# A change to a kernel

A Trainium2 kernel in raw Bass for eight cores. Each change is traced through the code before it is run; then its result is given, and at the end why.

## The inputs

From the reference program:

~~~python
D_MODEL = 1024
BATCH = 1
SEQ = 16384
DEPTH = 1
DEC_BATCH = 2
DEC_SEQ = 8192
PAST_LEN = 128
N_GROUPS = 3
WINDOWS = (128, 512, 2048)
DILATIONS = (1, 4, 16)
HEADS_PER_GROUP = 8
HEAD_DIM = 64
ATTN_WIDTH = HEADS_PER_GROUP * HEAD_DIM
QKV_WIDTH = N_GROUPS * ATTN_WIDTH
CONV_WIDTH = 512
CONV_K = 3
N_BRANCH = 2
IN_WIDTH = 3 * QKV_WIDTH + ATTN_WIDTH + 4 * CONV_WIDTH + N_BRANCH * D_MODEL
RMS_EPS = 1e-6
NEG_BIG = -1e30
kernel_name = "hybrid_dilated_attn_shortconv_encoder"
def setup_inputs(seed: int = 0) -> dict:
    key = jax.random.key(seed)
    ks = jax.random.split(key, 10)
    f32 = jnp.float32
    x_prompt = jax.random.normal(ks[0], (BATCH, SEQ, D_MODEL), f32)
    x_sample = jax.random.normal(ks[1], (DEC_BATCH, DEC_SEQ, D_MODEL), f32)
    norm_g = 1.0 + 0.02 * jax.random.normal(ks[2], (DEPTH, D_MODEL), f32)
    w_in = jax.random.normal(ks[3], (DEPTH, D_MODEL, IN_WIDTH), f32) * D_MODEL ** -0.5
    b_gate = 0.01 * jax.random.normal(ks[4], (DEPTH, N_BRANCH * D_MODEL), f32)
    conv_w = jax.random.normal(ks[5], (DEPTH, CONV_K, CONV_WIDTH), f32) * CONV_K ** -0.5
    w_attn_out = jax.random.normal(ks[6], (DEPTH, ATTN_WIDTH, D_MODEL), f32) * ATTN_WIDTH ** -0.5
    w_conv_out = jax.random.normal(ks[7], (DEPTH, CONV_WIDTH, D_MODEL), f32) * CONV_WIDTH ** -0.5
    w_o = jax.random.normal(ks[8], (DEPTH, D_MODEL, D_MODEL), f32) * D_MODEL ** -0.5
    final_g = 1.0 + 0.02 * jax.random.normal(ks[9], (D_MODEL,), f32)
    return {"x_prompt": x_prompt, "x_sample": x_sample, "norm_g": norm_g, "w_in": w_in,
            "b_gate": b_gate, "conv_w": conv_w, "w_attn_out": w_attn_out,
            "w_conv_out": w_conv_out, "w_o": w_o, "final_g": final_g}
~~~

## The kernel

This version passes the check below. Parts that the changes do not touch are left out, as marked.

~~~python
import contextlib
import numpy as np
import ml_dtypes
import concourse.bass as bass
import concourse.mybir as mybir
from concourse.bass_utils import run_bass_kernel_spmd
F32 = mybir.dt.float32
BF16 = mybir.dt.bfloat16
AF = mybir.ActivationFunctionType
ALU = mybir.AluOpType
NCORES = 8
D = 1024
INW = 9216
TOK_CORE = 4096
NOWN = 2048
XROWS = 6144
OWN0 = 1024
EPS = 1e-6
DIL = (1, 4, 16)
KTN = (17, 20, 32)
KOV = (1, 4, 16)
VB_T = 192
NT = XROWS // 128
WT = XROWS
X_BYTES = 84224
C_Q, C_K, C_V, C_ZA, C_HC, C_GB, C_GC, C_ZB, C_G = 0, 1536, 3072, 4608, 5120, 5632, 6144, 6656, 7168
CF_HB, CF_CW, CF_FL, CF_BG, CF_MH = 0, 16, 28, 32, 48
def _slopes():
    n = 24
    s = 2.0 ** (-8.0 * np.arange(1, n + 1) / n)
    return s.astype(np.float32).reshape(3, 8)
# ... lines 32 to 35 left out
    for t, base in enumerate((-64, 64)):
# ... lines 37 to 43 left out
def _patterns():
    idx = np.arange(128)
    p = np.zeros((128, 2, 64), np.float32)
    p[:, 0, :] = (idx < 64)[:, None]
    p[:, 1, :] = (idx >= 64)[:, None]
    return p.astype(ml_dtypes.bfloat16).reshape(128, 128)
class View:
    def __init__(self, ap2d):
        self.t = ap2d.tensor
        self.off = ap2d.offset
        self.ps = ap2d.ap[0][0]
        self.base = ap2d
    def ap(self, col, dims, p0=0, npart=128):
        return bass.AP(self.t, self.off + p0 * self.ps + col, [[self.ps, npart]] + [list(d) for d in dims])
    def cols(self, c0, n, p0=0, npart=128):
        return self.ap(c0, [[1, n]], p0, npart)
class Signal:
    def __init__(self, name, step=1):
        self.name, self.step = name, step
        self.total, self.sent, self.at = 0, 0, {}
        self.h = None
    def plan(self, key):
        self.total += self.step
        self.at[key] = self.total
    def done(self, ins, key):
        self.sent += self.step
        assert self.at[key] == self.sent, (self.name, key)
        ins.then_inc(self.h, self.step)
class Lane:
    def __init__(self, eng, own=None):
        self.e, self.own = eng, own
        self.met, self.held, self.n = {}, None, 0
    def wait_ge(self, sig, value):
        if value <= self.met.get(sig.name, 0):
            return
        self.met[sig.name] = value
        if self.held is not None:
            self.e.wait_ge(*self.held)
        self.held = (sig.h, value)
    def do(self, ins):
        if self.held is not None:
            ins._wait_ge(*self.held)
            self.held = None
        return ins
    def start(self):
        if self.held is not None:
            self.e.wait_ge(*self.held)
            self.held = None
        return self.e
    def keep(self, ins):
        self.do(ins).then_inc(self.own.h, 1)
        self.n += 1
    def wait_kept(self):
        self.wait_ge(self.own, self.n)
TILES = [8, 9, 10, 11, 7] + list(range(12, 41)) + list(range(0, 7)) + list(range(41, 48))
UNITS = [(hp, h, g) for hp in range(4) for h in range(2) for g in (2, 1, 0)]
CONV = [(sc, ct, c) for sc in range(4) for ct in range(4) for c in (2 * sc, 2 * sc + 1)]
WBLOCKS = []
for _hp in range(4):
    for _h in range(2):
# ... lines 104 to 107 left out
for _dt in range(4):
    WBLOCKS.append(C_G + _dt * 128)
    WBLOCKS.append(C_G + 1024 + _dt * 128)
def block_of(u, what):
    hp, h, g = UNITS[u]
    return (hp * 2 + h) * 10 + (9 if what == "za" else 3 * (2 - g) + "qkv".index(what))
def stage_a():
    out = []
    ev = []
    for i in range(9, NT):
        for sk, rank, kind in ((0, 0, "load"), (3, 1, "stat"), (3.7, 2, "norm"), (5.3, 3, "tr"), (5.4, 4, "ht")):
            ev.append((i + sk, -rank, i, kind))
    ev.sort()
    pos = 0
    out += [("load", 0), ("cw", 0, 0), ("consts",)]
    out += [("load", i) for i in range(1, 5)]
    out += [("stat", 0), ("stat", 1), ("norm", 0), ("tr", 0), ("stat", 2), ("cw", 0, 1)]
    out += [("norm", 1), ("tr", 1), ("ht", 0), ("stat", 3), ("cw", 0, 2)]
    out += [("norm", 2), ("tr", 2), ("ht", 1), ("stat", 4), ("cw", 0, 3)]
    out += [("norm", 3), ("tr", 3), ("ht", 2), ("norm", 4), ("ht", 3)]
    out += [("load", i) for i in range(5, 9)]
    for i in range(5, 8):
        out += [("stat", i), ("norm", i)]
    out += [("cw", 1, j) for j in range(4)]
    for k in range(32):
        out.append(("conv1", k))
        if k == 0:
            out += [("tr", 4), ("ht", 4)]
        out.append(("conv2", k))
        if k == 0:
            out += [("stat", 8), ("norm", 8)]
            out += [("cw", ct, j) for ct in (2, 3) for j in range(4)]
            for i in range(5, 9):
                out += [("tr", i), ("ht", i)]
        else:
            out.append(("store", k - 1))
            while pos < len(ev) and ev[pos][0] <= 21.5 + (k - 7) * 1.3:
                out.append((ev[pos][3], ev[pos][2]))
                pos += 1
        if k == 25:
            out += [("w", b) for b in range(3)]
        if k == 27:
            out += [("w", 3)]
    out.append(("store", 31))
    out += [(e[3], e[2]) for e in ev[pos:]]
    return out
def pieces(u):
    hp, h, g = UNITS[u]
    nload = KOV[g] if h else 0
    out = [("ustart", u)] + [("q", u, c) for c in range(4)]
    if g == 0:
        out += [("k", u, 128 * h + 512 * c, 512) for c in range(4)]
        if not h:
            out.append(("k", u, 2048, 128))
    else:
        out += [("k", u, 512 * c, 512) for c in range(nload // 4, KTN[g] // 4)]
    out += [("v", u, t0, min(4, KTN[g] - t0)) for t0 in range(nload, KTN[g], 4)]
    if not h:
        out.append(("save", u))
    return out
def stage_b():
    out = []
    taken, issued = [0], [4]
    def ahead(n):
        while issued[0] < min(taken[0] + n, len(WBLOCKS)):
            out.append(("w", issued[0]))
            issued[0] += 1
    def take(u):
        taken[0] += 4 if UNITS[u][2] == 0 else 3
    ahead(4)
    take(0)
    out.append(("etab", 0))
    out.extend(pieces(0))
    fin, late = [], []
    for u, (hp, h, g) in enumerate(UNITS):
        last = u + 1 == len(UNITS)
        if h == 1 and g == 2 and hp < 3:
            out.append(("etab", hp + 1))
        if last:
            ahead(7)
            nxt = []
        else:
            ahead(4)
            take(u + 1)
            nxt = pieces(u + 1)
        def values(i, u=u, g=g):
            out.append(("av", u, i))
            if g == 0 and i % 2 == 1:
                fin.append(("fin1", u, i // 2))
                fin.append(("fin2", u, i // 2))
        done = 0
        for i in range(8):
            out.append(("s", u, i))
            if fin:
                out.append(fin.pop(0))
            if i == 0 and late:
                late.pop()()
                if last:
                    out += [("cw1",), ("chunk", 0)]
            if g == 2:
                if i == 2:
                    values(0)
                    values(1)
                elif i > 2:
                    values(i - 1)
            elif i >= 1:
                values(i - 1)
            upto = len(nxt) * (i + 1) // 8
            out += nxt[done:upto]
            done = upto
        late.append(lambda values=values: values(7))
    late.pop()()
    out += fin
    ahead(8)
    return out
def stage_c():
    out = [("cw2",), ("chunk", 1), ("x3", 0), ("x3", 1)]
    mm = [0]
    def tick(b0):
        i = mm[0]
        out.append(("out", i, b0))
        mm[0] += 1
        if i:
            out.append(("fin", i - 1))
        if i + 2 < 32:
            out.append(("x3", i + 2))
    for c in range(8):
        for dt in range(8):
            out += [("gate", c, dt, 0), ("gate", c, dt, 1), ("br", c, dt, 0), ("br", c, dt, 1), ("merge", c, dt)]
            if c > 0 and dt % 2 == 1:
                tick(6)
        if c + 2 < 8:
            out.append(("chunk", c + 2))
    for k in range(4):
        tick((6, 0, 2, 4)[k])
    out.append(("fin", 31))
    return out
STAGE_A, STAGE_B, STAGE_C = stage_a(), stage_b(), stage_c()
class Signals:
    def __init__(self):
        self.made = []
        def S(name, step=1):
            self.made.append(Signal(name, step))
            return self.made[-1]
        self.tr = S("s_tr")
        self.cp = S("s_convproj")
        self.pj = S("s_proj")
        self.sc = S("s_scores")
        self.ov = S("s_values")
        self.gt = S("s_gateproj")
        self.br = S("s_branch")
        self.wo = S("s_outproj")
        self.sq = S("s_square")
        self.hta = S("s_hT_act")
        self.hc = S("s_hc")
        self.sz = S("s_silu")
        self.ea = S("s_edge_act")
# ... lines 265 to 270 left out
        self.sq2 = S("s_square_out")
        self.cst = S("s_consts")
        self.nm = S("s_norm")
        self.htd = S("s_hT_dve")
        self.u = S("s_u")
        self.gz = S("s_gz")
        self.ed = S("s_edge_dve")
        self.gcs = S("s_gcs")
        self.one = S("s_ones")
# ... lines 280 to 289 left out
        self.rstd2 = S("s_rstd_out")
        self.act_own, self.dve_own, self.pool_own = S("s_act_own"), S("s_dve_own"), S("s_pool_own")
        many = lambda name, n: [S("%s%d" % (name, i), 16) for i in range(n)]
        self.d_xa, self.d_w, self.d_cw = many("d_xa", 6), many("d_w", 8), many("d_cw", 8)
        self.d_c, self.d_c2, self.d_gb, self.d_fg = S("d_c", 16), S("d_c2", 16), S("d_gb", 16), S("d_fg", 16)
        self.d_gcs, self.d_e = many("d_gcs", 2), many("d_e", 2)
        self.d_kl, self.d_vl, self.d_ks, self.d_vs = many("d_kl", 2), many("d_vl", 2), many("d_ks", 3), many("d_vs", 3)
# ... lines 297 to 300 left out
        self.count()
    def count(self):
        self.hT = {}
        self.conv_use, self.piece_use, self.merge_use = [], [], []
        self.step_of = {}
        self.last_piece = {}
        for st in STAGE_A + STAGE_B + STAGE_C:
            kind, a = st[0], st[1:]
            if kind == "load":
                self.d_xa[a[0] % 6].plan(a[0])
            elif kind == "consts":
                self.cst.plan("half")
                self.cst.plan("patt")
                for s in (self.d_c, self.d_c2, self.d_gb):
                    s.plan(0)
            elif kind == "cw":
                n = 4 * a[0] + a[1]
# ... lines 318 to 320 left out
                self.rstd.plan(a[0])
            elif kind == "norm":
                self.nm.plan(a[0])
            elif kind == "tr":
                self.tr.plan(a[0])
            elif kind == "ht":
                sig = self.htd if (a[0] < 9 and a[0] % 2) else self.hta
                sig.plan(a[0])
                self.hT[TILES[a[0]]] = (sig, sig.at[a[0]])
            elif kind == "conv1":
                k = a[0]
                for what in ("hc", "gc", "zb"):
                    self.cp.plan((k, what))
                    self.conv_use.append((k, what))
                self.hc.plan(k)
                self.u.plan(k)
                self.sz.plan(k)
            elif kind == "conv2":
                k = a[0]
                sc, ct, c = CONV[k]
                self.cp.plan((k, "gb"))
                self.conv_use.append((k, "gb"))
                self.gz.plan(k)
                if c in (0, 7):
                    self.cp.plan((k, "edge"))
                    self.conv_use.append((k, "edge"))
                    self.ea.plan(k)
                    self.ed.plan(k)
                self.gcs.plan(k)
# ... lines 350 to 426 left out
        self.s_no = {key: n for n, key in enumerate(self.sc.at)}
        self.s_keys = list(self.sc.at)
        self.piece_no = {key: n for n, key in enumerate(self.piece_use)}
        self.conv_no = {key: n for n, key in enumerate(self.conv_use)}
        self.merge_no = {key: n for n, key in enumerate(self.merge_use)}
        self.fin_keys = list(self.gst.at)
    def conv_read(self, use):
        k, what = use
        sig = {"hc": self.hc, "gc": self.u, "zb": self.sz, "gb": self.gz, "edge": self.ed}[what]
        return sig, sig.at[k]
    def piece_read(self, use):
        if use[0] == "v":
            return self.vb, self.vb.at[use]
        if use[0] == "za":
            return self.thz, self.thz.at[use[1:]]
        return self.qk, self.qk.at[use]
    def merge_read(self, use):
        sig = self.tg if use[0] == "gate" else self.sg
        return sig, sig.at[use[1:]]
def build_program():
    nc = bass.Bass("TRN2", target_bir_lowering=False)
    xw = nc.dram_tensor("xw", [XROWS, D], F32, kind="ExternalInput")
    w_in = nc.dram_tensor("w_in", [INW, D], F32, kind="ExternalInput")
    w_ao = nc.dram_tensor("w_ao", [512, D], F32, kind="ExternalInput")
    w_co = nc.dram_tensor("w_co", [512, D], F32, kind="ExternalInput")
    w_o = nc.dram_tensor("w_o", [D, D], F32, kind="ExternalInput")
    gvec = nc.dram_tensor("gvec", [D], F32, kind="ExternalInput")
    fgvec = nc.dram_tensor("fgvec", [D], F32, kind="ExternalInput")
    cfp_d = nc.dram_tensor("cfp", [128, 32], F32, kind="ExternalInput")
    cbf_d = nc.dram_tensor("cbf", [128, 256], BF16, kind="ExternalInput")
    et_d = nc.dram_tensor("etab", [24 * 128, 256], BF16, kind="ExternalInput")
    y_d = nc.dram_tensor("y", [TOK_CORE, D], F32, kind="ExternalOutput")
    ga_d = nc.dram_tensor("ga_s", [4 * 128, TOK_CORE], BF16)
    gc_d = nc.dram_tensor("gc_s", [4 * 128, TOK_CORE], BF16)
    k_d = [nc.dram_tensor("k_s%d" % g, [128, KOV[g] * 128], BF16) for g in range(3)]
    v_d = [nc.dram_tensor("v_s%d" % g, [128, KOV[g] * VB_T], BF16) for g in range(3)]
    S = Signals()
    with contextlib.ExitStack() as es:
        def sb(name, shape, dt):
            return es.enter_context(nc.sbuf_tensor(name, shape, dt))
        hnT_t = sb("hnT", [128, 8 * WT], BF16)
# ... lines 468 to 470 left out
        cf_t = sb("cf", [128, 64], F32)
        stat_t = sb("stat", [128, 32], F32)
        cbf_t = sb("cbfs", [128, 256], BF16)
        patt_t = sb("patt", [128, 128], BF16)
        ps_t = es.enter_context(nc.psum_tensor("ps", [128, 4096], F32))
        for s in S.made:
            s.h = es.enter_context(nc.semaphore(s.name))
        hnT, wbf, etv, cf, stat = View(hnT_t[:]), View(wbf_t[:]), View(et_t[:]), View(cf_t[:]), View(stat_t[:])
        patc, patt, ident = View(cbf_t[:, 0:128]), View(patt_t[:]), View(cbf_t[:, 128:256])
        def xb(boff, nbytes, dt):
            a = X_t[:, boff // 2:(boff + nbytes) // 2]
            return View(a.bitcast(F32) if dt == F32 else a)
        def bank(b, nb=1):
            return View(ps_t[:, 512 * b:512 * (b + nb)])
        def bank_bf(b):
            return View(ps_t[:, 512 * b:512 * (b + 1)].bitcast(BF16))
        xa = [xb(4096 * i, 4096, F32) for i in range(6)]
        cw = [View(wbf_t[:, i * 1024:(i + 1) * 1024]) for i in range(8)] + [xb(24576 + 2048 * i, 2048, BF16) for i in range(8)]
        U_ = [xb(40960 + 2064 * i, 2064, F32) for i in range(4)]
        GZ_ = [xb(49216 + 2056 * i, 2056, F32) for i in range(4)]
# ... lines 491 to 494 left out
        gb = xb(70912, 4096, F32)
        xn_ = [xb(75008 + 2048 * i, 2048, BF16) for i in range(4)]
# ... lines 497 to 507 left out
        GA_ = [xb(16384, 4096, BF16), xb(40960, 4096, BF16)]
        GC_ = [xb(20480, 4096, BF16), xb(45056, 4096, BF16)]
# ... lines 510 to 515 left out
        def mrg(m, dt):
            return hnT.cols(dt * WT + m * 512, 512)
        def conv_cols(k):
            sc, ct, c = CONV[k]
            a0 = 1 if c == 0 else 0
            return ct, c, a0, (513 - a0 if c == 7 else 512 - a0)
        def tiles_of(g, quad, bi):
            if g == 0:
                return 4 * quad + bi, 4 * quad + bi + 1
            if g == 1:
                return 4 * bi + quad, 4 * (bi + 1) + quad
            return 4 * quad + bi, 16 + 4 * quad + bi
        def k_start(g, h):
            return OWN0 + NOWN * h - 64 * DIL[g]
# ... lines 530 to 535 left out
        def unit_ready(u):
            p = [x for x in pieces(u) if x[0] in "qkv"]
            return [x for x in p if x[0] != "v"][-1], [x for x in p if x[0] == "v"][-1]
        def scores_bank(n):
            return 2
        SA_LAST = {b: S.conv_read([u for n, u in enumerate(S.conv_use) if (n + 1) % 6 == b][-1]) for b in range(6)}
        PB_RING = (1, 4, 5, 0)
        PB_LAST = {b: S.piece_read([u for n, u in enumerate(S.piece_use) if PB_RING[n % 4] == b][-1]) for b in PB_RING}
        LAST_U = len(UNITS) - 1
        def sync_program(e):
            sp = Lane(e)
            for st in STAGE_A + STAGE_B + STAGE_C:
                kind, a = st[0], st[1:]
                if kind == "load":
                    i = a[0]
                    if i >= 6:
                        sp.wait_ge(S.nm, S.nm.at[i - 6])
                    S.d_xa[i % 6].done(sp.start().dma_start(
                        out=xa[i % 6].base, in_=bass.AP(xw, TILES[i] * 128 * D, [[D, 128], [1, D]])), i)
                elif kind == "consts":
                    S.d_c.done(e.dma_start(out=cbf_t[:], in_=cbf_d.ap()), 0)
                    S.d_c2.done(e.dma_start(out=cf.cols(CF_CW, 32), in_=cfp_d.ap()), 0)
                    S.d_gb.done(e.dma_start(out=gb.base, in_=bass.AP(gvec, 0, [[0, 128], [1, D]])), 0)
                elif kind == "store":
                    k = a[0]
                    ct, c, a0, n = conv_cols(k)
# ... lines 562 to 654 left out
        def gpsimd_program(e):
            po = Lane(e, S.pool_own)
            nstat = [0]
            def weights(sig, key, dst, col):
                sig.done(po.start().dma_start(out=dst, in_=bass.AP(w_in, col * D, [[D, 128], [1, D]])), key)
            def inverse_rms(sum_sig, key, out_sig):
                c0 = 3 * (nstat[0] % 8)
                nstat[0] += 1
                po.wait_ge(sum_sig, sum_sig.at[key])
                po.keep(e.tensor_scalar(out=stat.cols(c0 + 1, 1), in0=stat.cols(c0, 1), scalar1=1.0 / D,
                                        scalar2=EPS, op0=ALU.mult, op1=ALU.add))
                po.wait_ge(S.cst, S.cst.at["half"])
                po.wait_kept()
                out_sig.done(po.do(e.tensor_tensor(out=stat.cols(c0 + 2, 1), in0=stat.cols(c0 + 1, 1),
                                                   in1=cf.cols(CF_MH, 1), op=ALU.pow)), key)
            for st in STAGE_A + STAGE_B + STAGE_C:
                kind, a = st[0], st[1:]
                if kind == "cw":
                    ct, j = a
                    n = 4 * ct + j
                    if n == 1:
                        po.wait_ge(S.d_xa[3], 16)
                    weights(S.d_w[n] if n < 8 else S.d_cw[n - 8], ("cw", n), cw[n].base,
                            (C_HC, C_GC, C_ZB, C_GB)[j] + ct * 128)
                elif kind == "stat":
# ... lines 680 to 704 left out
        def tensor_program(e):
            pe = Lane(e)
            def wait_tokens(t0, n):
                for sig in (S.hta, S.htd):
                    need = [S.hT[t][1] for t in range(t0 // 128, (t0 + n - 1) // 128 + 1) if S.hT[t][0] is sig]
                    if need:
                        pe.wait_ge(sig, max(need))
            def project(bk, w, t0, n, c0=0):
                for kt in range(8):
                    ins = pe.do(e.matmul(bank(bk).cols(c0, n), lhsT=w.cols(kt * 128, 128), rhs=hnT.cols(kt * WT + t0, n),
                                         start=(kt == 0), stop=(kt == 7)))
                return ins
            def conv_bank(use):
                n = S.conv_no[use]
                if n >= 6:
                    sig, v = S.conv_read(S.conv_use[n - 6])
                    pe.wait_ge(sig, v)
                return (n + 1) % 6
            def piece_bank(use):
                n = S.piece_no[use]
                b = PB_RING[n % 4]
                sig, v = S.piece_read(S.piece_use[n - 4]) if n >= 4 else SA_LAST[b]
                pe.wait_ge(sig, v)
                return b
# ... lines 729 to 739 left out
            def piece_weights(b):
                pe.wait_ge(S.d_w[b % 8], S.d_w[b % 8].at[b])
                return View(wbf_t[:, (b % 8) * 1024:(b % 8 + 1) * 1024])
            def transposes(i):
                bk = 6 + i % 2
                if i == 0:
                    pe.wait_ge(S.d_c, 16)
                if i >= 2:
                    pe.wait_ge(*S.hT[TILES[i - 2]])
                pe.wait_ge(S.nm, S.nm.at[i])
                for kt in range(8):
                    ins = pe.do(e.transpose(out=bank_bf(bk).cols(kt * 128, 128), in_=xn_[i % 4].cols(kt * 128, 128),
                                            identity=ident.base))
                S.tr.done(ins, i)
            for st in STAGE_A:
                kind, a = st[0], st[1:]
                if kind == "tr":
                    transposes(a[0])
                elif kind in ("conv1", "conv2"):
                    k = a[0]
                    sc, ct, c = CONV[k]
                    s = OWN0 + 512 * c
                    for j, what in ((0, "hc"), (1, "gc"), (2, "zb")) if kind == "conv1" else ((3, "gb"),):
                        n = 4 * ct + j
                        wait_tokens(s, 512)
                        sig = S.d_w[n] if n < 8 else S.d_cw[n - 8]
                        pe.wait_ge(sig, sig.at["cw", n])
                        b = conv_bank((k, what))
                        S.cp.done(project(b, cw[n], s, 512), (k, what))
                    if kind == "conv2" and c in (0, 7):
                        tok = OWN0 - 1 if c == 0 else OWN0 + TOK_CORE
                        wait_tokens(tok, 1)
                        b = conv_bank((k, "edge"))
                        project(b, cw[4 * ct], tok, 1, 0)
                        S.cp.done(project(b, cw[4 * ct + 1], tok, 1, 1), (k, "edge"))
            for st in STAGE_B:
# ... lines 776 to 826 left out
                elif kind == "av":
# ... lines 828 to 837 left out
                    if n >= 2:
                        key = S.av_keys[n - 2]
                        sig = S.oa if UNITS[key[0]][2] == 2 else S.oacc
                        pe.wait_ge(sig, sig.at[key])
                    else:
                        pe.wait_ge(*S.hT[TILES[46 + n]])
                    pe.wait_ge(S.mk, S.mk.at[u, i, 1])
                    prv = pr_[S.s_no[a] % 3]
                    for hh in range(2):
# ... lines 847 to 906 left out
        def scalar_program(e):
            ac = Lane(e, S.act_own)
            nstat = [0]
            def square_sum(src, out, sig, key):
                c0 = 3 * (nstat[0] % 8)
                nstat[0] += 1
                sig.done(ac.do(e.activation(out=out, in_=src, func=AF.Square, accum_out=stat.cols(c0, 1))), key)
            def copy(out, in_):
                return ac.do(e.activation(out=out, in_=in_, func=AF.Copy))
            for st in STAGE_A:
                kind, a = st[0], st[1:]
                if kind == "stat":
                    i = a[0]
                    if i >= 4:
                        ac.wait_ge(S.tr, S.tr.at[i - 4])
                    ac.wait_ge(S.d_xa[i % 6], S.d_xa[i % 6].at[i])
                    square_sum(xa[i % 6].base, xn_[i % 4].base, S.sq, i)
                elif kind == "ht" and not (a[0] < 9 and a[0] % 2):
                    i = a[0]
                    ac.wait_ge(S.tr, S.tr.at[i])
                    S.hta.done(copy(hnT.ap(TILES[i] * 128, [[WT, 8], [1, 128]]),
                                    bank_bf(6 + i % 2).ap(0, [[128, 8], [1, 128]])), i)
                elif kind == "conv1":
                    k = a[0]
                    hcs, sz = hcs_[k % 2], sz_[k % 2]
                    bh = (S.conv_no[k, "hc"] + 1) % 6
                    bz = (S.conv_no[k, "zb"] + 1) % 6
                    if k >= 2:
                        ac.wait_ge(S.gz, S.gz.at[k - 2])
                        if k - 2 in S.ed.at:
                            ac.wait_ge(S.ed, S.ed.at[k - 2])
                    ac.wait_ge(S.cp, S.cp.at[k, "hc"])
                    S.hc.done(copy(hcs.base, bank(bh).cols(0, 512)), k)
                    ac.wait_ge(S.cp, S.cp.at[k, "zb"])
                    S.sz.done(ac.do(e.activation(out=sz.base, in_=bank(bz).cols(0, 512), func=AF.Silu)), k)
                elif kind == "conv2":
                    k = a[0]
                    hcs = hcs_[k % 2]
                    if CONV[k][2] in (0, 7):
                        be = (S.conv_no[k, "edge"] + 1) % 6
                        ac.wait_ge(S.u, S.u.at[k])
                        ac.wait_ge(S.cp, S.cp.at[k, "edge"])
                        S.ea.done(copy(hcs.cols(0, 1), bank(be).cols(0, 1)), k)
            for st in STAGE_B:
# ... lines 951 to 1025 left out
        def vector_program(e):
# ... lines 1027 to 1029 left out
            def inverse_rms_col():
                c0 = 3 * (nstat[0] % 8)
                nstat[0] += 1
                return stat.cols(c0 + 2, 1)
            for st in STAGE_A:
                kind, a = st[0], st[1:]
                if kind == "consts":
                    S.cst.done(dv.do(e.memset(cf.cols(CF_MH, 1), -0.5)), "half")
                    dv.wait_ge(S.d_c2, 16)
                    dv.keep(e.tensor_scalar(out=cf.cols(CF_HB, 16), in0=cf.cols(CF_BG, 16), scalar1=0.5,
                                            scalar2=None, op0=ALU.mult))
                    dv.wait_ge(S.d_c, 16)
                    for k in range(2):
                        ins = dv.do(e.tensor_scalar(out=patt.cols(64 * k, 64), in0=patc.cols(64 * k, 64),
# ... lines 1044 to 1046 left out
                elif kind == "norm":
                    i = a[0]
                    if i == 0:
                        dv.wait_ge(S.d_gb, 16)
                    dv.wait_ge(S.rstd, S.rstd.at[i])
                    S.nm.done(dv.do(e.scalar_tensor_tensor(out=xn_[i % 4].base, in0=xa[i % 6].base, scalar=inverse_rms_col(),
                                                           in1=gb.base, op0=ALU.mult, op1=ALU.mult)), i)
                elif kind == "ht" and a[0] < 9 and a[0] % 2:
                    i = a[0]
                    dv.wait_ge(S.tr, S.tr.at[i])
                    S.htd.done(dv.do(e.tensor_copy(out=hnT.ap(TILES[i] * 128, [[WT, 8], [1, 128]]),
                                                   in_=bank_bf(6 + i % 2).ap(0, [[128, 8], [1, 128]]))), i)
                elif kind == "conv1":
                    k = a[0]
                    U, hcs = U_[CONV[k][1]], hcs_[k % 2]
                    bg = (S.conv_no[k, "gc"] + 1) % 6
                    dv.wait_kept()
                    dv.wait_ge(S.hc, S.hc.at[k])
                    dv.wait_ge(S.cp, S.cp.at[k, "gc"])
                    S.u.done(dv.do(e.tensor_tensor(out=U.cols(2, 512), in0=bank(bg).cols(0, 512), in1=hcs.base,
                                                   op=ALU.mult)), k)
                elif kind == "conv2":
                    k = a[0]
                    ct, c, a0, n = conv_cols(k)
                    U, GZ, hcs, sz, gcs = U_[ct], GZ_[ct], hcs_[k % 2], sz_[k % 2], gcs_[k % 2]
                    bb = (S.conv_no[k, "gb"] + 1) % 6
                    dv.wait_ge(S.sz, S.sz.at[k])
                    dv.wait_ge(S.cp, S.cp.at[k, "gb"])
                    S.gz.done(dv.do(e.tensor_tensor(out=GZ.cols(1, 512), in0=bank(bb).cols(0, 512), in1=sz.base,
                                                    op=ALU.mult)), k)
                    if c in (0, 7):
                        be = (S.conv_no[k, "edge"] + 1) % 6
                        dv.wait_ge(S.ea, S.ea.at[k])
                        S.ed.done(dv.do(e.tensor_tensor(out=U.cols(1 if c == 0 else 514, 1), in0=bank(be).cols(1, 1),
                                                        in1=hcs.cols(0, 1), op=ALU.mult)), k)
                        dv.wait_ge(S.ed, S.ed.at[k])
                    cw0, cw1, cw2 = (cf.cols(CF_CW + ct * 3 + j, 1) for j in range(3))
                    cav = ca.cols(0, n)
# ... lines 1085 to 1221 left out
_CACHE = {}
# ... lines 1223 to 1248 left out
    bg = np.asarray(b_gate, np.float32)[0].reshape(16, 128).T
    cw = np.asarray(conv_w, np.float32)[0].reshape(3, 4, 128).transpose(2, 1, 0).reshape(128, 12)
    cbf = np.ascontiguousarray(np.concatenate([_CACHE["pat"], _CACHE["idn"]], axis=1))
    in_maps = []
    for (sid, t0, S) in lay:
# ... lines 1254 to 1272 left out
~~~

## The check

Each version is built for the chip and then run in the instruction-level simulator with its race detector on. The run must end, and the outputs must be finite and agree with the reference within bounds. A version can fail by a data race, a semaphore race, a deadlock, NaN or inf, wrong values, a read of memory that it has not written, or a refusal by the build. The simulator fills memory that was never written with NaN and refuses most reads of bytes that still belong to an earlier tile.

## Change 1, to the kernel above

~~~diff
--- before.py
+++ after.py
@@ -97,7 +97,9 @@
         self.wait_ge(self.own, self.n)
 TILES = [8, 9, 10, 11, 7] + list(range(12, 41)) + list(range(0, 7)) + list(range(41, 48))
 UNITS = [(hp, h, g) for hp in range(4) for h in range(2) for g in (2, 1, 0)]
-CONV = [(sc, ct, c) for sc in range(4) for ct in range(4) for c in (2 * sc, 2 * sc + 1)]
+CONV = [(0, 0, 0), (0, 1, 0), (0, 0, 1), (0, 1, 1), (0, 2, 0), (0, 3, 0), (0, 2, 1), (0, 3, 1)]
+CONV += [(sc, ct, c) for sc in range(1, 4) for ct in range(4) for c in (2 * sc, 2 * sc + 1)]
+ROLES = ("hc", "gc", "zb", "gb")
 WBLOCKS = []
 for _hp in range(4):
     for _h in range(2):
@@ -112,44 +114,34 @@
     hp, h, g = UNITS[u]
     return (hp * 2 + h) * 10 + (9 if what == "za" else 3 * (2 - g) + "qkv".index(what))
 def stage_a():
-    out = []
-    ev = []
-    for i in range(9, NT):
-        for sk, rank, kind in ((0, 0, "load"), (3, 1, "stat"), (3.7, 2, "norm"), (5.3, 3, "tr"), (5.4, 4, "ht")):
-            ev.append((i + sk, -rank, i, kind))
-    ev.sort()
-    pos = 0
-    out += [("load", 0), ("cw", 0, 0), ("consts",)]
-    out += [("load", i) for i in range(1, 5)]
-    out += [("stat", 0), ("stat", 1), ("norm", 0), ("tr", 0), ("stat", 2), ("cw", 0, 1)]
-    out += [("norm", 1), ("tr", 1), ("ht", 0), ("stat", 3), ("cw", 0, 2)]
-    out += [("norm", 2), ("tr", 2), ("ht", 1), ("stat", 4), ("cw", 0, 3)]
-    out += [("norm", 3), ("tr", 3), ("ht", 2), ("norm", 4), ("ht", 3)]
-    out += [("load", i) for i in range(5, 9)]
-    for i in range(5, 8):
-        out += [("stat", i), ("norm", i)]
-    out += [("cw", 1, j) for j in range(4)]
-    for k in range(32):
+    out = [("load", 0), ("gain",), ("load", 1), ("load", 2), ("load", 3), ("load", 4), ("consts",)]
+    for i in range(5):
+        out += [("stat", i), ("cw", 0, i) if i < 4 else ("cw", 1, 0), ("norm", i), ("hT", i)]
+        if i == 2:
+            out += [("load", 5), ("load", 6)]
+    out += [("load", i) for i in range(7, 14)]
+    out += [("cw", 1, 1), ("conv1", 0), ("stat", 5), ("stat", 6), ("cw", 1, 2), ("cw", 1, 3), ("norm", 5), ("hT", 5),
+            ("norm", 6), ("hT", 6), ("conv2", 0), ("store", 0)]
+    out += [("stat", 7), ("stat", 8), ("norm", 7), ("hT", 7), ("conv1", 1), ("norm", 8), ("hT", 8), ("load", 14)]
+    out += [("cw", ct, j) for ct in (2, 3) for j in range(4)]
+    out += [("conv2", 1), ("store", 1)]
+    stat, norm = 9, 9
+    for k in range(2, 32):
         out.append(("conv1", k))
-        if k == 0:
-            out += [("tr", 4), ("ht", 4)]
-        out.append(("conv2", k))
-        if k == 0:
-            out += [("stat", 8), ("norm", 8)]
-            out += [("cw", ct, j) for ct in (2, 3) for j in range(4)]
-            for i in range(5, 9):
-                out += [("tr", i), ("ht", i)]
-        else:
-            out.append(("store", k - 1))
-            while pos < len(ev) and ev[pos][0] <= 21.5 + (k - 7) * 1.3:
-                out.append((ev[pos][3], ev[pos][2]))
-                pos += 1
+        while stat < NT and 2 + (stat - 10) / 1.35 <= k:
+            out.append(("stat", stat))
+            stat += 1
+        out += [("conv2", k), ("store", k)]
+        while norm < NT and 2 + (norm - 9) / 1.35 <= k:
+            out += [("norm", norm), ("hT", norm)]
+            if norm + 6 < NT:
+                out.append(("load", norm + 6))
+            norm += 1
         if k == 25:
             out += [("w", b) for b in range(3)]
         if k == 27:
             out += [("w", 3)]
-    out.append(("store", 31))
-    out += [(e[3], e[2]) for e in ev[pos:]]
+    assert stat == NT and norm == NT
     return out
 def pieces(u):
     hp, h, g = UNITS[u]
@@ -243,13 +235,14 @@
     out.append(("fin", 31))
     return out
 STAGE_A, STAGE_B, STAGE_C = stage_a(), stage_b(), stage_c()
+def x_slot(i):
+    return i if i < 8 else 8 + i % 6
 class Signals:
     def __init__(self):
         self.made = []
         def S(name, step=1):
             self.made.append(Signal(name, step))
             return self.made[-1]
-        self.tr = S("s_tr")
         self.cp = S("s_convproj")
         self.pj = S("s_proj")
         self.sc = S("s_scores")
@@ -258,7 +251,6 @@
         self.br = S("s_branch")
         self.wo = S("s_outproj")
         self.sq = S("s_square")
-        self.hta = S("s_hT_act")
         self.hc = S("s_hc")
         self.sz = S("s_silu")
         self.ea = S("s_edge_act")
@@ -271,7 +263,6 @@
         self.sq2 = S("s_square_out")
         self.cst = S("s_consts")
         self.nm = S("s_norm")
-        self.htd = S("s_hT_dve")
         self.u = S("s_u")
         self.gz = S("s_gz")
         self.ed = S("s_edge_dve")
@@ -290,7 +281,8 @@
         self.rstd2 = S("s_rstd_out")
         self.act_own, self.dve_own, self.pool_own = S("s_act_own"), S("s_dve_own"), S("s_pool_own")
         many = lambda name, n: [S("%s%d" % (name, i), 16) for i in range(n)]
-        self.d_xa, self.d_w, self.d_cw = many("d_xa", 6), many("d_w", 8), many("d_cw", 8)
+        self.d_xa, self.d_w, self.d_cw = many("d_xa", 14), many("d_w", 8), many("d_cw", 8)
+        self.d_hT = many("d_hT", 4)
         self.d_c, self.d_c2, self.d_gb, self.d_fg = S("d_c", 16), S("d_c2", 16), S("d_gb", 16), S("d_fg", 16)
         self.d_gcs, self.d_e = many("d_gcs", 2), many("d_e", 2)
         self.d_kl, self.d_vl, self.d_ks, self.d_vs = many("d_kl", 2), many("d_vl", 2), many("d_ks", 3), many("d_vs", 3)
@@ -301,17 +293,18 @@
         self.count()
     def count(self):
         self.hT = {}
-        self.conv_use, self.piece_use, self.merge_use = [], [], []
+        self.piece_use, self.merge_use = [], []
         self.step_of = {}
         self.last_piece = {}
         for st in STAGE_A + STAGE_B + STAGE_C:
             kind, a = st[0], st[1:]
             if kind == "load":
-                self.d_xa[a[0] % 6].plan(a[0])
+                self.d_xa[x_slot(a[0])].plan(a[0])
+            elif kind == "gain":
+                self.d_gb.plan(0)
             elif kind == "consts":
-                self.cst.plan("half")
                 self.cst.plan("patt")
-                for s in (self.d_c, self.d_c2, self.d_gb):
+                for s in (self.d_c, self.d_c2):
                     s.plan(0)
             elif kind == "cw":
                 n = 4 * a[0] + a[1]
@@ -321,17 +314,14 @@
                 self.rstd.plan(a[0])
             elif kind == "norm":
                 self.nm.plan(a[0])
-            elif kind == "tr":
-                self.tr.plan(a[0])
-            elif kind == "ht":
-                sig = self.htd if (a[0] < 9 and a[0] % 2) else self.hta
+            elif kind == "hT":
+                sig = self.d_hT[a[0] % 4]
                 sig.plan(a[0])
                 self.hT[TILES[a[0]]] = (sig, sig.at[a[0]])
             elif kind == "conv1":
                 k = a[0]
                 for what in ("hc", "gc", "zb"):
                     self.cp.plan((k, what))
-                    self.conv_use.append((k, what))
                 self.hc.plan(k)
                 self.u.plan(k)
                 self.sz.plan(k)
@@ -339,11 +329,9 @@
                 k = a[0]
                 sc, ct, c = CONV[k]
                 self.cp.plan((k, "gb"))
-                self.conv_use.append((k, "gb"))
                 self.gz.plan(k)
                 if c in (0, 7):
                     self.cp.plan((k, "edge"))
-                    self.conv_use.append((k, "edge"))
                     self.ea.plan(k)
                     self.ed.plan(k)
                 self.gcs.plan(k)
@@ -427,11 +415,9 @@
         self.s_no = {key: n for n, key in enumerate(self.sc.at)}
         self.s_keys = list(self.sc.at)
         self.piece_no = {key: n for n, key in enumerate(self.piece_use)}
-        self.conv_no = {key: n for n, key in enumerate(self.conv_use)}
         self.merge_no = {key: n for n, key in enumerate(self.merge_use)}
         self.fin_keys = list(self.gst.at)
-    def conv_read(self, use):
-        k, what = use
+    def conv_read(self, k, what):
         sig = {"hc": self.hc, "gc": self.u, "zb": self.sz, "gb": self.gz, "edge": self.ed}[what]
         return sig, sig.at[k]
     def piece_read(self, use):
@@ -484,7 +470,8 @@
             return View(ps_t[:, 512 * b:512 * (b + nb)])
         def bank_bf(b):
             return View(ps_t[:, 512 * b:512 * (b + 1)].bitcast(BF16))
-        xa = [xb(4096 * i, 4096, F32) for i in range(6)]
+        xa = [View(hnT_t[:, kt * WT + 4096:kt * WT + 6144].bitcast(F32)) for kt in range(8)]
+        xa += [xb(4096 * i, 4096, F32) for i in range(6)]
         cw = [View(wbf_t[:, i * 1024:(i + 1) * 1024]) for i in range(8)] + [xb(24576 + 2048 * i, 2048, BF16) for i in range(8)]
         U_ = [xb(40960 + 2064 * i, 2064, F32) for i in range(4)]
         GZ_ = [xb(49216 + 2056 * i, 2056, F32) for i in range(4)]
@@ -536,9 +523,10 @@
         def unit_ready(u):
             p = [x for x in pieces(u) if x[0] in "qkv"]
             return [x for x in p if x[0] != "v"][-1], [x for x in p if x[0] == "v"][-1]
-        def scores_bank(n):
-            return 2
-        SA_LAST = {b: S.conv_read([u for n, u in enumerate(S.conv_use) if (n + 1) % 6 == b][-1]) for b in range(6)}
+        def conv_bank(k, what):
+            return 4 * ((k + 1) % 2) if what == "edge" else 4 * (k % 2) + ROLES.index(what)
+        SA_LAST = {4 * (k % 2) + j: S.conv_read(k, what) for k in (30, 31) for j, what in enumerate(ROLES)}
+        SA_LAST[0] = S.conv_read(31, "edge")
         PB_RING = (1, 4, 5, 0)
         PB_LAST = {b: S.piece_read([u for n, u in enumerate(S.piece_use) if PB_RING[n % 4] == b][-1]) for b in PB_RING}
         LAST_U = len(UNITS) - 1
@@ -548,13 +536,19 @@
                 kind, a = st[0], st[1:]
                 if kind == "load":
                     i = a[0]
-                    if i >= 6:
+                    if i >= 14:
                         sp.wait_ge(S.nm, S.nm.at[i - 6])
-                    S.d_xa[i % 6].done(sp.start().dma_start(
-                        out=xa[i % 6].base, in_=bass.AP(xw, TILES[i] * 128 * D, [[D, 128], [1, D]])), i)
+                    S.d_xa[x_slot(i)].done(sp.start().dma_start(
+                        out=xa[x_slot(i)].base, in_=bass.AP(xw, TILES[i] * 128 * D, [[D, 128], [1, D]])), i)
+                elif kind == "hT":
+                    i = a[0]
+                    sp.wait_ge(S.nm, S.nm.at[i])
+                    S.d_hT[i % 4].done(sp.start().dma_start_transpose(
+                        out=hnT.ap(TILES[i] * 128, [[WT, 8], [1, 128]]), in_=xn_[i % 4].base), i)
                 elif kind == "consts":
                     S.d_c.done(e.dma_start(out=cbf_t[:], in_=cbf_d.ap()), 0)
                     S.d_c2.done(e.dma_start(out=cf.cols(CF_CW, 32), in_=cfp_d.ap()), 0)
+                elif kind == "gain":
                     S.d_gb.done(e.dma_start(out=gb.base, in_=bass.AP(gvec, 0, [[0, 128], [1, D]])), 0)
                 elif kind == "store":
                     k = a[0]
@@ -661,19 +655,13 @@
                 c0 = 3 * (nstat[0] % 8)
                 nstat[0] += 1
                 po.wait_ge(sum_sig, sum_sig.at[key])
-                po.keep(e.tensor_scalar(out=stat.cols(c0 + 1, 1), in0=stat.cols(c0, 1), scalar1=1.0 / D,
-                                        scalar2=EPS, op0=ALU.mult, op1=ALU.add))
-                po.wait_ge(S.cst, S.cst.at["half"])
-                po.wait_kept()
-                out_sig.done(po.do(e.tensor_tensor(out=stat.cols(c0 + 2, 1), in0=stat.cols(c0 + 1, 1),
-                                                   in1=cf.cols(CF_MH, 1), op=ALU.pow)), key)
+                out_sig.done(po.do(e.tensor_scalar(out=stat.cols(c0 + 2, 1), in0=stat.cols(c0, 1), scalar1=EPS,
+                                                   scalar2=-0.5, op0=ALU.add, op1=ALU.pow)), key)
             for st in STAGE_A + STAGE_B + STAGE_C:
                 kind, a = st[0], st[1:]
                 if kind == "cw":
                     ct, j = a
                     n = 4 * ct + j
-                    if n == 1:
-                        po.wait_ge(S.d_xa[3], 16)
                     weights(S.d_w[n] if n < 8 else S.d_cw[n - 8], ("cw", n), cw[n].base,
                             (C_HC, C_GC, C_ZB, C_GB)[j] + ct * 128)
                 elif kind == "stat":
@@ -705,21 +693,13 @@
         def tensor_program(e):
             pe = Lane(e)
             def wait_tokens(t0, n):
-                for sig in (S.hta, S.htd):
-                    need = [S.hT[t][1] for t in range(t0 // 128, (t0 + n - 1) // 128 + 1) if S.hT[t][0] is sig]
-                    if need:
-                        pe.wait_ge(sig, max(need))
+                for t in range(t0 // 128, (t0 + n - 1) // 128 + 1):
+                    pe.wait_ge(*S.hT[t])
             def project(bk, w, t0, n, c0=0):
                 for kt in range(8):
                     ins = pe.do(e.matmul(bank(bk).cols(c0, n), lhsT=w.cols(kt * 128, 128), rhs=hnT.cols(kt * WT + t0, n),
                                          start=(kt == 0), stop=(kt == 7)))
                 return ins
-            def conv_bank(use):
-                n = S.conv_no[use]
-                if n >= 6:
-                    sig, v = S.conv_read(S.conv_use[n - 6])
-                    pe.wait_ge(sig, v)
-                return (n + 1) % 6
             def piece_bank(use):
                 n = S.piece_no[use]
                 b = PB_RING[n % 4]
@@ -740,36 +720,42 @@
             def piece_weights(b):
                 pe.wait_ge(S.d_w[b % 8], S.d_w[b % 8].at[b])
                 return View(wbf_t[:, (b % 8) * 1024:(b % 8 + 1) * 1024])
-            def transposes(i):
-                bk = 6 + i % 2
-                if i == 0:
-                    pe.wait_ge(S.d_c, 16)
-                if i >= 2:
-                    pe.wait_ge(*S.hT[TILES[i - 2]])
-                pe.wait_ge(S.nm, S.nm.at[i])
-                for kt in range(8):
-                    ins = pe.do(e.transpose(out=bank_bf(bk).cols(kt * 128, 128), in_=xn_[i % 4].cols(kt * 128, 128),
-                                            identity=ident.base))
-                S.tr.done(ins, i)
+            def conv_weights(ct, what):
+                n = 4 * ct + ROLES.index(what)
+                sig = S.d_w[n] if n < 8 else S.d_cw[n - 8]
+                pe.wait_ge(sig, sig.at["cw", n])
+                return cw[n]
+            def conv_free(k, what):
+                if k >= 2:
+                    pe.wait_ge(*S.conv_read(k - 2, what))
+                if what == "hc" and k >= 1 and k - 1 in S.ed.at:
+                    pe.wait_ge(*S.conv_read(k - 1, "edge"))
+            FIRST = [("hc", 0), ("hc", 1), ("gc", 0), ("gc", 1), ("hc", 2), ("gc", 2), ("zb", 0), ("zb", 1), ("hc", 3),
+                     ("gc", 3), ("zb", 2), ("zb", 3), ("gb", 0), ("gb", 1), ("gb", 2), ("gb", 3)]
             for st in STAGE_A:
                 kind, a = st[0], st[1:]
-                if kind == "tr":
-                    transposes(a[0])
+                if kind == "conv1" and a[0] == 0:
+                    for what, t in FIRST:
+                        w = conv_weights(0, what)
+                        wait_tokens(OWN0 + 128 * t, 128)
+                        ins = project(conv_bank(0, what), w, OWN0 + 128 * t, 128, 128 * t)
+                        if t == 3:
+                            S.cp.done(ins, (0, what))
                 elif kind in ("conv1", "conv2"):
                     k = a[0]
                     sc, ct, c = CONV[k]
                     s = OWN0 + 512 * c
-                    for j, what in ((0, "hc"), (1, "gc"), (2, "zb")) if kind == "conv1" else ((3, "gb"),):
-                        n = 4 * ct + j
+                    for what in () if k == 0 else ROLES[:3] if kind == "conv1" else ROLES[3:]:
+                        w = conv_weights(ct, what)
                         wait_tokens(s, 512)
-                        sig = S.d_w[n] if n < 8 else S.d_cw[n - 8]
-                        pe.wait_ge(sig, sig.at["cw", n])
-                        b = conv_bank((k, what))
-                        S.cp.done(project(b, cw[n], s, 512), (k, what))
+                        conv_free(k, what)
+                        S.cp.done(project(conv_bank(k, what), w, s, 512), (k, what))
                     if kind == "conv2" and c in (0, 7):
                         tok = OWN0 - 1 if c == 0 else OWN0 + TOK_CORE
                         wait_tokens(tok, 1)
-                        b = conv_bank((k, "edge"))
+                        if k >= 1:
+                            pe.wait_ge(*S.conv_read(k - 1, "hc"))
+                        b = conv_bank(k, "edge")
                         project(b, cw[4 * ct], tok, 1, 0)
                         S.cp.done(project(b, cw[4 * ct + 1], tok, 1, 1), (k, "edge"))
             for st in STAGE_B:
@@ -840,7 +826,7 @@
                         sig = S.oa if UNITS[key[0]][2] == 2 else S.oacc
                         pe.wait_ge(sig, sig.at[key])
                     else:
-                        pe.wait_ge(*S.hT[TILES[46 + n]])
+                        pe.wait_ge(*SA_LAST[6 + n])
                     pe.wait_ge(S.mk, S.mk.at[u, i, 1])
                     prv = pr_[S.s_no[a] % 3]
                     for hh in range(2):
@@ -910,7 +896,8 @@
             def square_sum(src, out, sig, key):
                 c0 = 3 * (nstat[0] % 8)
                 nstat[0] += 1
-                sig.done(ac.do(e.activation(out=out, in_=src, func=AF.Square, accum_out=stat.cols(c0, 1))), key)
+                sig.done(ac.do(e.activation(out=out, in_=src, func=AF.Square, scale=1.0 / 32,
+                                           accum_out=stat.cols(c0, 1))), key)
             def copy(out, in_):
                 return ac.do(e.activation(out=out, in_=in_, func=AF.Copy))
             for st in STAGE_A:
@@ -918,19 +905,13 @@
                 if kind == "stat":
                     i = a[0]
                     if i >= 4:
-                        ac.wait_ge(S.tr, S.tr.at[i - 4])
-                    ac.wait_ge(S.d_xa[i % 6], S.d_xa[i % 6].at[i])
-                    square_sum(xa[i % 6].base, xn_[i % 4].base, S.sq, i)
-                elif kind == "ht" and not (a[0] < 9 and a[0] % 2):
-                    i = a[0]
-                    ac.wait_ge(S.tr, S.tr.at[i])
-                    S.hta.done(copy(hnT.ap(TILES[i] * 128, [[WT, 8], [1, 128]]),
-                                    bank_bf(6 + i % 2).ap(0, [[128, 8], [1, 128]])), i)
+                        ac.wait_ge(*S.hT[TILES[i - 4]])
+                    ac.wait_ge(S.d_xa[x_slot(i)], S.d_xa[x_slot(i)].at[i])
+                    square_sum(xa[x_slot(i)].base, xn_[i % 4].base, S.sq, i)
                 elif kind == "conv1":
                     k = a[0]
                     hcs, sz = hcs_[k % 2], sz_[k % 2]
-                    bh = (S.conv_no[k, "hc"] + 1) % 6
-                    bz = (S.conv_no[k, "zb"] + 1) % 6
+                    bh, bz = conv_bank(k, "hc"), conv_bank(k, "zb")
                     if k >= 2:
                         ac.wait_ge(S.gz, S.gz.at[k - 2])
                         if k - 2 in S.ed.at:
@@ -943,7 +924,7 @@
                     k = a[0]
                     hcs = hcs_[k % 2]
                     if CONV[k][2] in (0, 7):
-                        be = (S.conv_no[k, "edge"] + 1) % 6
+                        be = conv_bank(k, "edge")
                         ac.wait_ge(S.u, S.u.at[k])
                         ac.wait_ge(S.cp, S.cp.at[k, "edge"])
                         S.ea.done(copy(hcs.cols(0, 1), bank(be).cols(0, 1)), k)
@@ -1034,7 +1015,6 @@
             for st in STAGE_A:
                 kind, a = st[0], st[1:]
                 if kind == "consts":
-                    S.cst.done(dv.do(e.memset(cf.cols(CF_MH, 1), -0.5)), "half")
                     dv.wait_ge(S.d_c2, 16)
                     dv.keep(e.tensor_scalar(out=cf.cols(CF_HB, 16), in0=cf.cols(CF_BG, 16), scalar1=0.5,
                                             scalar2=None, op0=ALU.mult))
@@ -1049,17 +1029,12 @@
                     if i == 0:
                         dv.wait_ge(S.d_gb, 16)
                     dv.wait_ge(S.rstd, S.rstd.at[i])
-                    S.nm.done(dv.do(e.scalar_tensor_tensor(out=xn_[i % 4].base, in0=xa[i % 6].base, scalar=inverse_rms_col(),
+                    S.nm.done(dv.do(e.scalar_tensor_tensor(out=xn_[i % 4].base, in0=xa[x_slot(i)].base, scalar=inverse_rms_col(),
                                                            in1=gb.base, op0=ALU.mult, op1=ALU.mult)), i)
-                elif kind == "ht" and a[0] < 9 and a[0] % 2:
-                    i = a[0]
-                    dv.wait_ge(S.tr, S.tr.at[i])
-                    S.htd.done(dv.do(e.tensor_copy(out=hnT.ap(TILES[i] * 128, [[WT, 8], [1, 128]]),
-                                                   in_=bank_bf(6 + i % 2).ap(0, [[128, 8], [1, 128]]))), i)
                 elif kind == "conv1":
                     k = a[0]
                     U, hcs = U_[CONV[k][1]], hcs_[k % 2]
-                    bg = (S.conv_no[k, "gc"] + 1) % 6
+                    bg = conv_bank(k, "gc")
                     dv.wait_kept()
                     dv.wait_ge(S.hc, S.hc.at[k])
                     dv.wait_ge(S.cp, S.cp.at[k, "gc"])
@@ -1069,13 +1044,13 @@
                     k = a[0]
                     ct, c, a0, n = conv_cols(k)
                     U, GZ, hcs, sz, gcs = U_[ct], GZ_[ct], hcs_[k % 2], sz_[k % 2], gcs_[k % 2]
-                    bb = (S.conv_no[k, "gb"] + 1) % 6
+                    bb = conv_bank(k, "gb")
                     dv.wait_ge(S.sz, S.sz.at[k])
                     dv.wait_ge(S.cp, S.cp.at[k, "gb"])
                     S.gz.done(dv.do(e.tensor_tensor(out=GZ.cols(1, 512), in0=bank(bb).cols(0, 512), in1=sz.base,
                                                     op=ALU.mult)), k)
                     if c in (0, 7):
-                        be = (S.conv_no[k, "edge"] + 1) % 6
+                        be = conv_bank(k, "edge")
                         dv.wait_ge(S.ea, S.ea.at[k])
                         S.ed.done(dv.do(e.tensor_tensor(out=U.cols(1 if c == 0 else 514, 1), in0=bank(be).cols(1, 1),
                                                         in1=hcs.cols(0, 1), op=ALU.mult)), k)
~~~

### Trace

1. Hunks in diff order.
 - `CONV`, `ROLES`: first eight conv steps become (0,0,0), (0,1,0), (0,0,1), (0,1,1) and so on.
 - `stage_a`: steps "tr"/"ht" become "hT", consts split into "gain" and "consts", new pacing of stat, norm and load.
 - `x_slot`, `d_xa` (14), `d_hT` (4): new slots and semaphores; `tr`, `hta`, `htd`, "half" leave.
 - `count`: plans follow the new steps; `conv_use` and `conv_no` leave.
 - `xa`: eight slots inside hnT columns 4096..6143 of each kt, six in X bytes 0..24575.
 - `conv_bank`, `SA_LAST`: eight PSUM banks; `scores_bank` leaves.
 - SP: loads by slot, `dma_start_transpose` from `xn_` to hnT.
 - Pool: one `tensor_scalar` in place of two instructions; one pacing wait leaves.
 - PE: transposes leave, `FIRST` order for k=0, `conv_free`; the first two av steps wait on `SA_LAST[6 + n]`.
 - ACT: Square with scale 1/32, hT copies leave. DVE: memset of -0.5 and hT copies leave.

2. Does the step list deadlock? Each engine follows one list, so a wait on a later entry can deadlock. conv1 0 needs hT 0..3 and cw 0..3, all in the first loop. The edge of k=0 is token 1023, tile 7, `TILES[4]`, hT 4. conv1 2 is (0,0,1), tokens 1536..2047, tiles 12..15, hT 5..8; hT 8 is listed just after conv1 1. k=9 has c=3, tiles 20..23, entries 13..16; norms listed by k=8 reach 9+8.1, so 17. k=25 has c=7, entries 29..32, and its edge is tile 40, entry 33; norms by k=24 reach 38. Nothing waits forward.

3. Do the loops end? At k=2 stat runs 9 and 10, norm runs 9. At k=31 stat may reach 49 and norm 48, so both end at 48 entries and the assert holds. Stat i needs hT i-4: stat 11 at k=3 needs hT 7, present. Load i+6 follows norm i, well ahead of stat i+6.

4. Load slots: 8..13 map to 10, 11, 12, 13, 8, 9; load 14 takes slot 10 again and waits `S.nm.at[8]`. The hnT slots 0..7 cover tiles 32..47. Tile 32 is entry 25, and its transpose waits nm 25, which DVE reaches after norms 0..7. The earlier Square reads precede those norms through rstd. The overwrite is ordered.

5. Can two transposes share one semaphore in flight? hT i waits nm i, which follows rstd i, which follows sq i, and ACT's stat i waits `*S.hT[TILES[i - 4]]`. So hT i-4 has its full 16 before hT i is issued, and `xn_[i % 4]` is safe within stage A. All transposes come from SP, one stream, so the crossbar rule about two streams in the Trainium skill's DMA page is not touched. Element size is 2 bytes; xn at 75008 is a multiple of 32, and so are the hnT starts. Whether the builder takes the three-dimensional output is not printed.

6. PSUM in stage A. Bank 4*(k%2)+j is rewritten at k+2 after the reader of k through `conv_free`. Edge k uses the hc bank of k+1: k=1 uses bank 0 after hc 0 was read; conv1 2 then waits hc 0 and ed 1. For k=0 the edge is in bank 4, and conv1 1 waits ed 0. `FIRST` completes each 128-column group before opening another in that bank; a later start clears bits, not data, as the PSUM page says. The cp order at t==3 is hc, gc, zb, gb, as planned.

7. Values. Sum of (x/32)^2 is the mean over 1024; Pool adds EPS and raises to -0.5. One instruction replaces two, so the own wait between them is not needed. Stage C's square sum is left out; `square_sum` takes its signal as an argument, so the shared scale probably covers it. U and GZ are held per ct, so interleaving two ct values keeps each carry, and `dv.wait_kept()` covers the copies.

8. Removed waits at the change from stage A to B. Before, PE ran `transposes(47)` after `pe.wait_ge(S.nm, S.nm.at[i])`, then stage B. Every stage B product thus followed the last read of xa, gb and xn. Now PE's first pieces wait `SA_LAST`: bank 1 u 30, bank 4 hc 31, bank 5 u 31, bank 0 ed 31. Norm 47 needs k ≥ 30.15, so it is listed after conv2 31, behind all four of those. hT 47 is later still, and it is a DMA that reads xn[3], X bytes 81152..83199.

9. Who waits for hT 44..47? Tiles 44..47 are read by keys of half h=1, from unit 3. Units 0 to 2 have h=0, whose g=2 keys span tokens 0..4095, tiles 0..31, entries 40 at most. The old av line waited on entries 46 and 47; the new one waits zb 31 and gb 31. That closes PSUM banks 6 and 7 but says nothing about xn. DVE order does not cover a DMA still reading xn.

10. Does stage B write bytes 70912..83199, or slots 12 and 13 at 16384..24575, during units 0 to 2? The buffer lines after `xn_` and the readers of the pieces are left out. X is 84224 bytes, just over the end of xn, and `GA_`/`GC_` show X is reused. A value accumulator, a score tile or a key buffer there would be written with no wait on `d_hT`. If a left-out line waits on all four d_hT totals before such a write, the question closes; none printed does.

11. `scores_bank` is removed; its callers, if any, are in left-out lines, and a constant 2 suggests dead code. `S.hta`, `S.htd` and `S.tr` have no printed users left.

12. Weighing. Stage A is ordered in every trip traced. The printed lines drop the only printed ordering of stage B behind the last norms and of xn reuse behind the last four transposes. The layout that decides it is not printed, so the forecast leans only slightly to a data race between the last transposes (or norms) and the first stage B writes into X. A builder refusal of the transposing DMA comes next.

Verdict before the run: it fails with a data race (chance of passing: 47 in 100).

### Result

The version was refused by the build.

~~~text
AssertionError: tensor_scalar on nc.gpsimd: op0=add and op1=pow must each be one of bypass, add, subtract, mult, max, min, is_equal, is_gt, is_ge, is_le, is_lt, the Pool engine's TENSOR_SCALAR op set (neuron-cc: NCC_IXCG966 "Instruction engine check failed (Pool)"; a bit-vector op pair is a Vector-engine-only form there, NCC_IBIR766). not_equal and the bit-vector ops run on nc.vector.tensor_scalar; divide, pow, mod and abs_max on neither engine's tensor_scalar
  line 1212, in kernel: _CACHE["nc"] = build_program()
  line 1193, in build_program: block.gpsimd(gpsimd_program)
  line 668, in gpsimd_program: inverse_rms(S.sq, a[0], S.rstd)
  line 658, in inverse_rms: out_sig.done(po.do(e.tensor_scalar(out=stat.cols(c0 + 2, 1), in0=stat.cols(c0, 1), scalar1=EPS,
~~~

## Trying a fix

The message refuses `tensor_scalar` on nc.gpsimd with op0=add and op1=pow: pow is outside the Pool engine's TENSOR_SCALAR set. The line is the new `out_sig.done(po.do(e.tensor_scalar(...` in `inverse_rms`, first reached from the "stat" step for `S.sq`. Change 1 set it off by folding two Pool instructions into one. Step 7 of the trace checked the arithmetic and the own wait, not the operation set. The message also excludes pow from the Vector engine's `tensor_scalar`, so moving the line does not help. The kernel before the change raised to -0.5 by a Pool `tensor_tensor` against column `CF_MH`, and was accepted. A repair must supply that form, the memset of the column, its "half" signal and plan, and the own wait between the two instructions. The 1/32 scale in `square_sum` can stay, so the first instruction only adds EPS. No other printed line uses pow.

~~~diff
--- before.py
+++ after.py
@@ -304,4 +304,5 @@
                 self.d_gb.plan(0)
             elif kind == "consts":
+                self.cst.plan("half")
                 self.cst.plan("patt")
                 for s in (self.d_c, self.d_c2):
@@ -656,6 +657,10 @@
                 nstat[0] += 1
                 po.wait_ge(sum_sig, sum_sig.at[key])
-                out_sig.done(po.do(e.tensor_scalar(out=stat.cols(c0 + 2, 1), in0=stat.cols(c0, 1), scalar1=EPS,
-                                                   scalar2=-0.5, op0=ALU.add, op1=ALU.pow)), key)
+                po.keep(e.tensor_scalar(out=stat.cols(c0 + 1, 1), in0=stat.cols(c0, 1), scalar1=EPS,
+                                        scalar2=None, op0=ALU.add))
+                po.wait_ge(S.cst, S.cst.at["half"])
+                po.wait_kept()
+                out_sig.done(po.do(e.tensor_tensor(out=stat.cols(c0 + 2, 1), in0=stat.cols(c0 + 1, 1),
+                                                   in1=cf.cols(CF_MH, 1), op=ALU.pow)), key)
             for st in STAGE_A + STAGE_B + STAGE_C:
                 kind, a = st[0], st[1:]
@@ -1016,4 +1021,5 @@
                 kind, a = st[0], st[1:]
                 if kind == "consts":
+                    S.cst.done(dv.do(e.memset(cf.cols(CF_MH, 1), -0.5)), "half")
                     dv.wait_ge(S.d_c2, 16)
                     dv.keep(e.tensor_scalar(out=cf.cols(CF_HB, 16), in0=cf.cols(CF_BG, 16), scalar1=0.5,
~~~

Only add remains in the Pool `tensor_scalar`, and pow returns in the accepted `tensor_tensor`. "half" is planned and sent before "patt", and DVE sets `CF_MH` before norm 0, so no cycle forms. Column c0 + 1 is free and reused only eight statistics later. The risk is a fault the refusal hid: the build may reject the shape of `dma_start_transpose`, or stage B may write X bytes while the last norms or transposes still read them. That keeps the chance near even. Chance of passing: 52 in 100.

The patched version passed the check.

The patch cures the fault for the check, and the run bears that out; it was not run on a chip. The 1/32 scale and the transposing DMA stay; the one-instruction form goes. "A repair must supply" the "half" signal is too strong: a memset of `CF_MH` on Pool before its loop, issued through `po.keep`, would be covered by the restored `po.wait_kept()`, without a wait on DVE. No run tested the three hunks separately.

## Why change 1 failed

The case turns on a rule of the build, and it comes from the message: each operation of an instruction has to be in the set allowed for that instruction on that engine. The refusal falls while the Pool program is being emitted, so no wait, bank or value was tested in that run.

Before the change these lines were protected by their split. The Pool instruction with two scalars only multiplied and added, and the power was a tensor operand's work. The wait on "half" kept Pool from reading the column of -0.5 before DVE had written it.

On a chip. The build refuses this version, so no program exists and nothing reaches a chip.

The trace in hindsight. Step 7 went wrong. It says Pool "adds EPS and raises to -0.5" and that "One instruction replaces two, so the own wait between them is not needed". The arithmetic is right, and the wait would be needless if one instruction could do both, but that it could was assumed. The removed lines were a clue: they kept a column of -0.5 and used `tensor_tensor` only to apply `ALU.pow`, a detour that a second `tensor_scalar` with the constant -0.5 would have made needless if it could take `pow`.

Steps 8 to 10 suspect a race between the last norms and transposes and the first stage B writes. The patched version keeps those lines and passed, so no such race was reported there. The lines that would show whether a wait orders those writes, or whether they fall on other bytes, are left out. The verdict was right that the version fails and wrong that a data race is the reason. Step 12's runner-up was a refusal of the transposing DMA; that DMA is also in the patched version, which built.

The pacing counts of steps 2 and 3 recount correctly.

To carry over. When a change gives an instruction a new operation or moves it to another engine, as folding two instructions into one `tensor_scalar` can, check each of its operations against the op set that the builder allows for that instruction on that engine. A removed `tensor_tensor` with a constant column is a hint that the scalar form was not available.
